# A change to a kernel

A Trainium2 kernel in Tile. Each change is traced through the code before it is run; then its result is given, and at the end why.

## The inputs

From the reference program:

~~~python
D_MODEL = 1024
BATCH = 1
SEQ = 512
DEPTH = 2
N_META = 16
EXPAND = 2
D_INNER = EXPAND * D_MODEL
GLA_HEADS = 4
GLA_DK = D_INNER // 2
GLA_DV = D_INNER
GLA_HK = GLA_DK // GLA_HEADS
GLA_HV = GLA_DV // GLA_HEADS
GLA_RANK = 16
GLA_TAU = 16.0
GLA_CHUNK = 64
GLA_PROJ = 2 * GLA_DK + GLA_DV + D_INNER + GLA_RANK
DIFF_HEAD_DIM = 128
DIFF_HEADS = D_INNER // (2 * DIFF_HEAD_DIM)
DIFF_PROJ = 4 * D_INNER
DIFF_QBLOCK = 128
REL_BUCKETS = 32
REL_MAX_EXACT = 16
REL_MAX_DIST = 128
EPS = 1e-6
N_GLA = (DEPTH + 1) // 2
N_DIFF = DEPTH // 2
kernel_name = "hybrid_gla_diffattn_meta_trunk"
_drawn_inputs = setup_inputs
def setup_inputs(seed: int = 0) -> dict:
    key = jax.random.key(seed)
    ks = jax.random.split(key, 16)
    nrm = jax.random.normal
    f32 = jnp.float32
    return {
        "x": nrm(ks[0], (BATCH, SEQ, D_MODEL), f32),
        "meta": nrm(ks[1], (N_META, D_MODEL), f32),
        "g_norm": 1.0 + 0.02 * nrm(ks[2], (DEPTH, D_MODEL), f32),
        "gla_w_in": nrm(ks[3], (N_GLA, D_MODEL, GLA_PROJ), f32) * D_MODEL ** -0.5,
        "gla_w_gate_up": nrm(ks[4], (N_GLA, GLA_RANK, GLA_DK), f32) * GLA_RANK ** -0.5,
        "gla_b_gate": 0.1 * nrm(ks[5], (N_GLA, GLA_DK), f32),
        "gla_gnorm": 1.0 + 0.02 * nrm(ks[6], (N_GLA, D_INNER), f32),
        "gla_w_out": nrm(ks[7], (N_GLA, D_INNER, D_MODEL), f32) * D_INNER ** -0.5,
        "diff_w_in": nrm(ks[8], (N_DIFF, D_MODEL, DIFF_PROJ), f32) * D_MODEL ** -0.5,
        "diff_lam": 0.1 * nrm(ks[9], (N_DIFF, 4, DIFF_HEAD_DIM), f32),
        "diff_gnorm": 1.0 + 0.02 * nrm(ks[10], (N_DIFF, 2 * DIFF_HEAD_DIM), f32),
        "diff_w_out": nrm(ks[11], (N_DIFF, D_INNER, D_MODEL), f32) * D_INNER ** -0.5,
        "rel_bias": 0.5 * nrm(ks[12], (REL_BUCKETS, DIFF_HEADS), f32),
        "g_final": 1.0 + 0.02 * nrm(ks[13], (D_MODEL,), f32),
    }
def setup_inputs(seed=0):
    import zlib
    import numpy as np
    out = dict(_drawn_inputs(seed))
    spreads = {}
    factors = {'gla_gnorm': 4.768, 'diff_gnorm': 8.0, 'g_final': 2.746}
    for name, (base, spread) in spreads.items():
        noise = np.random.default_rng([zlib.crc32(name.encode()), seed]).standard_normal(out[name].shape)
        drawn = base * np.exp(spread * noise) if base else spread * noise
        out[name] = __import__('jax').numpy.asarray(drawn.astype(out[name].dtype))
    for name, factor in factors.items():
        out[name] = (out[name] * factor).astype(out[name].dtype)
    return out
~~~

## The kernel

This version passes the check below. Parts that the changes do not touch are left out, as marked.

~~~python
import math
from collections import deque
from contextlib import ExitStack
import numpy as np
import concourse.bass as bass
import concourse.tile as tile
from concourse import mybir
from concourse._compat import with_exitstack
F32 = mybir.dt.float32
F32R = mybir.dt.float32r
I32 = mybir.dt.int32
AF = mybir.ActivationFunctionType
ALU = mybir.AluOpType
AX = mybir.AxisListType
PSUM = bass.MemoryType.PSUM
P = 128
D = 1024
NM = 16
M3 = 96
NR = 512
L = NM + NR
DI = 2048
KT = D // P
HT = L // 2
G_HEADS, G_HK, G_HV = 4, 256, 512
D_HEADS = 8
RANK = 16
EPS = 1e-6
LAM_INIT = 0.8 - 0.6 * math.exp(-0.3)
NEG = -1.0e30
DECAY_LIMIT = -60.0
NBUCK = 32
TLEN = 656
MASKS = ("diag", 1, 2, 4, 8, 16, 32, 64)
def shape_constants():
    ident = np.eye(P, dtype=np.float32)
    j, i = np.arange(P)[:, None], np.arange(P)[None, :]
    tri = (j <= i).astype(np.float32)
    levels = [ident]
    for s in MASKS[1:]:
        same = (j // (2 * s)) == (i // (2 * s))
# ... lines 42 to 48 left out
    for t in range(TLEN):
# ... lines 50 to 54 left out
        else:
            large = 16 + int(math.log(n / 16.0) / math.log(8.0) * 16 + 1e-9)
            hot[min(large, NBUCK - 1), t] = 1.0
    return {"ident": ident, "tri": tri, "levels": np.stack(levels), "hot": hot, "short": short}
class Weaver:
    def __init__(self):
        self.queue, self.late, self.left = deque(), [], 0.0
    def add(self, gen, us=0.0):
        self.queue.append(gen)
        self.left += us
        return gen
    def defer(self, us, fn):
        self.late.append([us, fn])
    def spent(self, us):
        for d in self.late:
            d[0] -= us
        while self.late and self.late[0][0] <= 0:
            self.late.pop(0)[1]()
    def fill(self, us):
        while us > 0 and self.queue:
            try:
                c = next(self.queue[0])
            except StopIteration:
                self.queue.popleft()
                continue
            us -= c
            self.left -= c
            self.spent(c)
    def finish(self, gen=None):
        while self.queue and (gen is None or gen in self.queue):
            self.fill(0.1)
    def settle(self):
        while self.late:
            if self.queue:
                self.fill(0.1)
            else:
                self.late.pop(0)[1]()
class Weights:
    def __init__(self, load, split):
        self.load, self.split = load, split
        self.todo, self.raws, self.ready = deque(), deque(), deque()
    def want(self, key, subs):
        for i, sub in enumerate(subs):
            self.todo.append((key if i == 0 else None, sub))
    def preload(self):
        self.raws.append(self.load(*self.todo[0][0]))
    def ahead(self):
        if self.todo:
            key, sub = self.todo.popleft()
            if key is not None:
                self.raw = self.raws.popleft() if self.raws else self.load(*key)
                nxt = next((k for k, _ in self.todo if k is not None), None)
                if nxt is not None:
                    self.raws.append(self.load(*nxt))
            self.ready.append(self.split(self.raw, *sub))
    def take(self):
        if not self.ready:
            self.ahead()
        w = self.ready.popleft()
        if not self.ready:
            self.ahead()
        return w
@with_exitstack
def trunk(ctx, tc, x, meta, g_norm, gla_w_in, gla_w_gate_up, gla_b_gate, gla_gnorm, gla_w_out,
          diff_w_in, diff_lam, diff_gnorm, diff_w_out, rel_bias, g_final,
          c_ident, c_tri, c_levels, c_hot, c_short, out):
    nc = tc.nc
    act, dve, pe, pool, sp = nc.scalar, nc.vector, nc.tensor, nc.gpsimd, nc.sync
    ctx.enter_context(tc.manual_schedule(engines={mybir.EngineType.PE}))
    x = x[0]
    g_w_in, g_w_up, g_b, g_gn, g_w_out = (
        gla_w_in[0], gla_w_gate_up[0], gla_b_gate, gla_gnorm[0], gla_w_out[0])
    d_w_in, d_lam, d_gn, d_w_out = diff_w_in[0], diff_lam[0], diff_gnorm[0], diff_w_out[0]
    cp = ctx.enter_context(tc.tile_pool(name="cp", bufs=1))
    wp = ctx.enter_context(tc.tile_pool(name="wp", bufs=2))
    dp = ctx.enter_context(tc.tile_pool(name="dp", bufs=2, space=bass.MemoryType.DRAM))
    pp_pool = ctx.enter_context(tc.tile_pool(name="pp", bufs=2, space=PSUM))
    ps_pool = ctx.enter_context(tc.tile_pool(name="ps", bufs=4, space=PSUM))
    xp = ctx.enter_context(tc.tile_pool(name="xp", bufs=1))
    kp = ctx.enter_context(tc.tile_pool(name="kp", bufs=1))
    uid = [0]
    def T(p, shape, dt, tag, **kw):
        uid[0] += 1
        return p.tile(shape, dt, tag=tag, name=f"{tag}_{uid[0]}", **kw)
    def pp_tile():
        return T(pp_pool, [P, 2, 512], F32, "pp")
    def ps_tile():
        return T(ps_pool, [P, 512], F32, "ps")
    def h2(t):
        return t.rearrange("p (a b) -> p a b", a=2)
    def split(hi, lo, src, scale=None):
        if scale is None:
            act.activation(hi, src, AF.Copy)
            dve.tensor_tensor(lo, src, hi.bitcast(F32), op=ALU.subtract)
        else:
            act.activation(hi, src, AF.Copy, scale=scale)
            dve.scalar_tensor_tensor(lo, src, scale, hi.bitcast(F32), op0=ALU.mult, op1=ALU.subtract)
    def load_w(w, r0, nk, c0):
        ncol = 2048 // nk
        t = T(wp, [P, nk, ncol], F32, "raw")
        sp.dma_start(t, w[r0:r0 + nk * P, c0:c0 + ncol].rearrange("(k p) c -> p k c", p=P))
        return t
    def split_w(raw, ca, into=None):
        nk, ncol = raw.shape[1], raw.shape[2] // 2
        wh, wl = into() if into else [T(wp, [P, nk, ncol], F32R, tag) for tag in ("wh", "wl")]
        for ks in (slice(0, nk // 2), slice(nk // 2, nk)):
            split(wh[:, ks, :], wl[:, ks, :], raw[:, ks, ca:ca + ncol])
        return wh, wl
    W = Weaver()
    ws = Weights(load_w, split_w)
    def mm3(ps, a, b, first=True, last=True):
        pairs = ((a[0], b[0]), (a[0], b[1]), (a[1], b[0]))
        for n, (l, r) in enumerate(pairs):
            pe.matmul(ps, l, r, start=first and n == 0, stop=last and n == 2)
    def split3(dst, src, lo, scale=None):
        kw = {} if scale is None else {"scale": scale}
        hi = dst[:32].bitcast(F32)
        act.activation(dst[:32], src, AF.Copy, **kw)
        act.activation(dst[96 - lo:128 - lo], src, AF.Copy, **kw)
        if scale is None:
            dve.tensor_tensor(dst[lo:lo + 32], src, hi, op=ALU.subtract)
        else:
            dve.scalar_tensor_tensor(dst[lo:lo + 32], src, scale, hi, op0=ALU.mult, op1=ALU.subtract)
    def project(w, xs, n0, nn, banks, ks=range(KT)):
        (wh, wl), (xh, xl) = w, xs
        nk = wh.shape[1]
        for k in ks:
            for n, (a, b) in enumerate(((wh, xh), (wh, xl), (wl, xh))):
                for i, bank in enumerate(banks):
                    pe.matmul(bank, a[:, k, :], b[:, k, n0 + i * nn:n0 + (i + 1) * nn],
                              start=k == 0 and n == 0, stop=k == nk - 1 and n == 2)
            yield 3 * len(banks) * max(nn / 2400.0, 0.107)
    def run(gen):
        for _ in gen:
            pass
    def rstd_of(dst, ss, n, np_=P):
        dve.tensor_scalar(dst, ss, 1.0 / n, EPS, op0=ALU.mult, op1=ALU.add)
        pool.tensor_tensor(dst, dst, mhalf[:np_, :dst.shape[1]], op=ALU.pow)
    BLK = [(0, NM)] + [(NM + P * b, P) for b in range(4)]
    class Head:
        pass
    xh = T(xp, [P, KT, L], F32R, "xh")
    xl = T(xp, [P, KT, L], F32R, "xl")
    xs = (xh, xl)
    b_all = T(kp, [P, KT, L], F32, "keep")
    gctx = ctx.enter_context(ExitStack())
    hp = gctx.enter_context(tc.tile_pool(name="hp", bufs=1))
    hT = T(hp, [P, KT, L], F32, "hT")
    gp = gctx.enter_context(tc.tile_pool(name="gp", bufs=1))
    tp = gctx.enter_context(tc.tile_pool(name="tp", bufs=5))
    def tmp():
        return T(tp, [P, L], F32, "t")
    ones = cp.tile([P, P], F32, name="ones")
    dve.memset(ones, 1.0)
    one1 = ones[:, 0:1]
    mhalf = cp.tile([P, 8], F32, name="mhalf")
    dve.memset(mhalf, -0.5)
    warm = ps_tile()
    for _ in range(12):
        pe.matmul(warm[:, :P], ones, ones, start=True, stop=True)
    ident = cp.tile([P, P], F32, name="ident")
    sp.dma_start(ident, c_ident)
    xt = []
    rows34 = cp.tile([34, P], F32, name="rows34")
    for b, tag in enumerate(("S", "qs", "ks", "qsh", "qsl")):
        t0, n = BLK[b]
        t = T(gp, [P, D], F32, tag)
        sp.dma_start(t[:n], meta if b == 0 else x[(b - 1) * P:b * P])
        xt.append(t)
        if b == 1:
            sp.dma_start(rows34[:16], g_norm.rearrange("l (k p) -> (l k) p", p=P))
            sp.dma_start(rows34[16:32], g_gn.rearrange("(k p) -> k p", p=P))
            sp.dma_start(rows34[32:34], d_gn.rearrange("(k p) -> k p", p=P))
    glr_raw = T(gp, [P, KT, RANK], F32, "a0")
    sp.dma_start(glr_raw, g_w_in[:, 6144:6160].rearrange("(k p) c -> p k c", p=P))
    def want_cols(w, cols):
        for c in cols:
            ws.want((w, 0, KT, c), [(0,), (P,)])
    want_cols(g_w_in, [2048, 2048 + 256])
    ws.preload()
    wup = T(gp, [P, D], F32, "S1")
    dve.memset(wup, 0.0)
    for r in (0, 32, 64):
        sp.dma_start(wup[r:r + RANK], g_w_up)
    for r in (16, 80):
        sp.dma_start(wup[r:r + 1], g_b)
    tri = cp.tile([P, P], F32, name="tri")
    sp.dma_start(tri, c_tri)
    short = cp.tile([32, NM + 2], F32, name="short")
    sp.dma_start(short, c_short)
    act.preload_act_table_set("natural_log_exp_and_others")
    glr = [T(gp, [P, KT, 96], F32R, tag) for tag in ("kd", "kdt0")]
    for t in glr:
        dve.memset(t.bitcast(F32), 0.0)
    gs = T(gp, [P, L], F32R, "a1")
    dve.memset(gs.bitcast(F32), 1.0)
    yt = [T(gp, [P, 4, L], F32, f"y{i}") for i in range(2)]
    xm0 = T(gp, [P, D], F32, "S0")
    sums0 = T(gp, [P, 10], F32, "sums0")
    raws = {}
    def squares(b):
        sq = T(gp, [P, D], F32, "z")
        n = BLK[b][1]
        act.activation(sq[:n], xt[b][:n], AF.Square, accum_out=sums0[:n, b:b + 1])
    def factor(b):
        n = BLK[b][1]
        rstd_of(sums0[:n, 5 + b:6 + b], sums0[:n, b:b + 1], D, n)
    def scaled(b):
        n = BLK[b][1]
        for i in range(2):
            o = yt[i][:, b - 1, :512] if b else xm0[:NM, i * 512:(i + 1) * 512]
            dve.tensor_scalar(o, xt[b][:n, i * 512:(i + 1) * 512], sums0[:n, 5 + b:6 + b], None, op0=ALU.mult)
    def raw_turn(b):
        n = BLK[b][1]
        raws[b] = [ps_tile().rearrange("p (k c) -> p k c", k=4) for _ in range(2)]
        for i, pt in enumerate(raws[b]):
            for k in range(4):
                pe.transpose(pt[:, k, :n], xt[b][:n, (4 * i + k) * P:(4 * i + k + 1) * P], ident[:n, :n])
    def raw_copy(b, i, eng):
        t0, n = BLK[b]
        o, pt = hT[:, 4 * i:4 * i + 4, t0:t0 + n], raws[b][i][:, :, :n]
        if eng is act:
            act.activation(o, pt, AF.Copy)
        else:
            dve.tensor_copy(o, pt)
    def turned(b, ks):
        for k in ks:
            pe.transpose(pts[k][:, (b - 1) * P:b * P], yt[k // 4][:, b - 1, k % 4 * P:(k % 4 + 1) * P], ident)
    with tc.manual_schedule(engines={mybir.EngineType.Activation, mybir.EngineType.DVE}):
        squares(0)
        factor(0)
        scaled(0)
        raw_turn(1)
        squares(1)
        pm = ps_tile()
        pe.transpose(pm[:, KT * NM:KT * NM + 34], rows34, ident[:34, :34])
        gains = cp.tile([P, 34], F32, name="gains")
        dve.tensor_copy(gains, pm[:, KT * NM:KT * NM + 34])
        g_sb = gains[:, :16].rearrange("p (l k) -> p l k", l=2)
        gn_sb, dg_sb = gains[:, 16:32], gains[:, 32:34]
        factor(1)
        pm = pm[:, :KT * NM].rearrange("p (k m) -> p k m", k=KT)
        for k in range(KT):
            pe.transpose(pm[:, k, :], xm0[:NM, k * P:(k + 1) * P], ident[:NM, :NM])
        raw_copy(1, 0, dve)
        squares(2)
        scaled(1)
        raw_copy(1, 1, act)
        xm = tmp()[:, :KT * NM].rearrange("p (k m) -> p k m", k=KT)
        dve.tensor_tensor(xm, pm, g_sb[:, 0, :].unsqueeze(2).to_broadcast([P, KT, NM]), op=ALU.mult)
        factor(2)
        squares(3)
        raw_turn(2)
        pq = [pp_tile() for _ in range(2)]
        pts = [pq[k // 2][:, k % 2, :] for k in range(4)]
        turned(1, range(4))
        split(xh[:, :, :NM], xl[:, :, :NM], xm)
        scaled(2)
        raw_copy(2, 1, act)
        raw_copy(2, 0, dve)
        turned(2, range(4))
        factor(3)
        squares(4)
        raw_turn(0)
        scaled(3)
        raw_copy(0, 0, act)
        raw_copy(0, 1, act)
        turned(3, range(4))
        for c in (0, 32, 64):
            split(glr[0][:, :, c:c + RANK], glr[1][:, :, c:c + RANK], glr_raw)
        factor(4)
        scaled(4)
        turned(4, range(4))
        for k in range(KT):
            if k >= 4:
                pts.append(ps_tile())
                for b in range(1, 5):
                    turned(b, [k])
            split(xh[:, k, NM:], xl[:, k, NM:], pts[k], scale=g_sb[:, 0, k:k + 1])
    wur = T(gp, [P, D], F32R, "kdt1")
    act.activation(wur, wup, AF.Copy)
    dve.tensor_tensor(wur[64:96], wup[64:96], wur[64:96].bitcast(F32), op=ALU.subtract)
    tri16 = cp.tile([P, P], F32R, name="tri16")
    dve.tensor_scalar(tri16, tri, 1.0 / 16.0, None, op0=ALU.mult)
    def proj_full(done, xs=xs):
        w = ws.take()
        pp = pp_tile()
        yield from project(w, xs, 0, HT, [pp[:, 0, :HT], pp[:, 1, :HT]])
        done(pp[:, :, :HT])
    def q_gla_qk(hd, s):
        c = 256 * hd
        want_cols(g_w_in, [c, 1024 + c])
        def gen():
            s.qs = T(gp, [P, 2, L], F32, "qs")
            s.ks = T(gp, [P, 2, L], F32, "ks")
            for dst, sc, sign in ((s.qs, 1.0 / 16.0, 1.0), (s.ks, 1.0, -1.0)):
                for i in range(2):
                    e = tmp()
                    src = b_all[:, 2 * hd + i, :]
                    if sign < 0:
                        dve.tensor_scalar(e, src, DECAY_LIMIT, None, op0=ALU.max)
                        src = e
                    act.activation(e, src, AF.Exp, scale=sign)
                    def done(pp):
                        dve.scalar_tensor_tensor(h2(dst[:, i, :]), pp, sc, h2(e), op0=ALU.mult, op1=ALU.mult)
                    yield from proj_full(done)
        return W.add(gen())
    def to_tokens(vt, blocks, c0, one=True):
        if one:
            pq = pp_tile()
            pt, pm = pq[:, 0, :], pq[:32, 1, :P]
        else:
            pt, pm = ps_tile(), ps_tile()[:32, :P]
        pe.transpose(pm, vt[:, c0:c0 + 32], ident)
        for b, (t0, n) in enumerate(blocks[1:]):
            pe.transpose(pt[:, b * P:(b + 1) * P], vt[:, t0:t0 + n], ident)
        return pt, pm
    def q_gla_v(hd, s):
        if hd:
            want_cols(g_w_in, [2048 + 512 * hd, 2048 + 512 * hd + 256])
        def gen():
            s.vm = T(gp, [M3, 512], F32R, "vm0")
            s.v = [T(gp, [P, 4, 512], F32R, f"v{i}") for i in range(2)]
            for m in range(4):
                def done(pp, m=m):
                    vt = tmp()
                    if hd:
                        act.activation(h2(vt), pp, AF.Copy)
                    else:
                        dve.tensor_copy(h2(vt), pp)
                    def post():
                        pt, pm = to_tokens(vt, BLK, 0, hd == 0)
                        cs = slice(m * P, (m + 1) * P)
                        split(s.v[0][:, :, cs], s.v[1][:, :, cs], pt.rearrange("p (b c) -> p b c", b=4))
                        split3(s.vm[:, cs], pm, 32, short[:, NM:NM + 1])
                    W.defer(1.4, post)
                yield from proj_full(done)
        return W.add(gen())
    def gla_gate(hd, s, m, src):
        e, zg = tmp(), tmp()
        act.activation(h2(e), src, AF.Tanh, scale=0.5)
        act.activation(h2(zg), src, AF.Copy, scale=gn_sb[:, 4 * hd + m:4 * hd + m + 1])
        dve.scalar_tensor_tensor(s.z[:, m, :], e, 1.0, zg, op0=ALU.add, op1=ALU.mult)
    def q_gla_z(hd, s, half, raw=False):
        want_cols(g_w_in, [4096 + 512 * hd + 256 * half])
        def gen():
            if half == 0:
                s.z = T(gp, [P, 4, L], F32, "z")
            for m in (2 * half, 2 * half + 1):
                def done(pp, m=m):
                    if raw:
                        dve.tensor_copy(h2(s.z[:, m, :]), pp)
                    else:
                        gla_gate(hd, s, m, pp)
                yield from proj_full(done)
        return W.add(gen())
    def q_gla_out(hd, s, sink=None):
        for i in range(2):
            ws.want((g_w_out, 512 * hd, 4, 512 * i), [(0,), (256,)])
        def gen():
            for c in range(4):
                wh, wl = ws.take()
                for mm in range(2):
                    m = 2 * c + mm
                    pp = pp_tile()
                    for k in range(4):
                        for n, (a, yy) in enumerate(((wh, s.y[0]), (wh, s.y[1]), (wl, s.y[0]))):
                            for i in range(2):
                                pe.matmul(pp[:, i, :HT], a[:, k, mm * P:(mm + 1) * P], yy[k][:, i * HT:(i + 1) * HT],
                                          start=k == 0 and n == 0, stop=k == 3 and n == 2)
                        yield 0.68
                    dve.tensor_tensor(h2(hT[:, m, :]), h2(hT[:, m, :]), pp[:, :, :HT], op=ALU.add)
                    if sink is not None:
                        sink(m)
        return W.add(gen())
    heads = [Head() for _ in range(G_HEADS)]
    q_gla_v(0, heads[0])
    q_gla_z(0, heads[0], 0, raw=True)
    pg = pp_tile()
    for k, _ in enumerate(project(glr, xs, 0, HT, [pg[:96, 0, :HT], pg[:96, 1, :HT]])):
        if k >= 4:
            W.fill(0.6)
    gh = T(gp, [P, L], F32R, "a0")
    act.activation(h2(gs[0:RANK]), pg[0:RANK, :, :HT], AF.Copy)
    dve.tensor_copy(h2(gs[64:64 + RANK]), pg[64:64 + RANK, :, :HT])
    act.activation(h2(gh[32:32 + RANK]), pg[32:32 + RANK, :, :HT], AF.Copy)
    dve.tensor_tensor(h2(gs[32:32 + RANK]), pg[32:32 + RANK, :, :HT], h2(gh[32:32 + RANK]).bitcast(F32), op=ALU.subtract)
    for b in (3, 4):
        raw_turn(b)
        raw_copy(b, 0, dve)
        raw_copy(b, 1, act)
    lgs = {}
    def decay_u(b):
        t0, n = BLK[b]
        e = T(gp, [P, D], F32, ("qs", "ks")[b % 2])
        lh = T(gp, [P, D], F32R, ("qsh", "S", "y0")[b % 3])
        ll = T(gp, [P, D], F32R, ("qsl", "S0", "y1")[b % 3])
        pus = [ps_tile() for _ in range(2)]
        for i, pu in enumerate(pus):
            pe.matmul(pu[:n], gs[:, t0:t0 + n], wur[:, 512 * i:512 * (i + 1)], start=True, stop=True)
            act.activation(e[:n, 512 * i:512 * (i + 1)], pu[:n], AF.Abs)
        act.activation(e[:n], e[:n], AF.Exp, scale=-1.0)
        act.activation(e[:n], e[:n], AF.Ln, bias=one1[:n])
        for i, pu in enumerate(pus):
            ei = e[:n, 512 * i:512 * (i + 1)]
            dve.scalar_tensor_tensor(ei, pu[:n], 0.0, ei, op0=ALU.min, op1=ALU.subtract)
        split(lh[:n], ll[:n], e[:n])
        lgs[b] = lh, ll
    def decay_sum(b):
        t0, n = BLK[b]
        lh, ll = lgs.pop(b)
        for i in range(2):
            pb = ps_tile().rearrange("p (k c) -> p k c", k=4)
            for k in range(4):
                cs = slice((4 * i + k) * P, (4 * i + k + 1) * P)
                pe.matmul(pb[:, k, :n], lh[:n, cs], tri16[:n, :n], start=True, stop=False)
                pe.matmul(pb[:, k, :n], ll[:n, cs], tri16[:n, :n], start=False, stop=True)
            dve.tensor_copy(b_all[:, 4 * i:4 * i + 4, t0:t0 + n], pb[:, :, :n])
    for b, us in enumerate((2.4, 4, 2.2, 2.2, 2.2, 0, 0)):
        if b < 5:
            decay_u(b)
            W.fill(us)
        if b >= 2:
            decay_sum(b - 2)
            W.fill((0, 0, 2.2, 2.2, 2.2, 3.5, 0)[b])
    eL = T(hp, [P, KT, 5], F32, "eL")
    act.activation(eL, b_all[:, :, NM - 1::P], AF.Exp)
    fl = T(hp, [P, 2], F32, "fl")
    dve.tensor_scalar(gn_sb, gn_sb, 0.5, None, op0=ALU.mult)
    dve.tensor_reduce(fl[:, 0:1], b_all[:, :, NM - 1::P], axis=AX.XY, op=ALU.min)
    dve.tensor_scalar(fl[:, 1:2], fl[:, 0:1], DECAY_LIMIT, None, op0=ALU.is_lt)
    W.fill(2.0)
    pf = ps_tile()
    pe.matmul(pf[0:1, 0:1], fl[:, 1:2], one1, start=True, stop=True)
    fi = T(hp, [1, 1], I32, "fi")
    dve.tensor_copy(fi, pf[0:1, 0:1])
    bdr = T(dp, [D_HEADS, TLEN], F32, "bdr")
    lam = cp.tile([P, 1], F32, name="lam")
    dgs = cp.tile([P, 2], F32, name="dgs")
    def second_layer_setup():
        tab = T(cp, [NBUCK + 1, D_HEADS], F32, "tab")
        dve.memset(tab, NEG)
        sp.dma_start(tab[:NBUCK], rel_bias)
        n = TLEN // 2
        hots = [tmp(), tmp()]
        for i in range(2):
            sp.dma_start(hots[i][:NBUCK + 1, :n], c_hot[:, i * n:(i + 1) * n])
        W.fill(4.0)
        for i in range(2):
            hot, bsb = hots[i], tmp()
            ps = ps_tile()
            pe.matmul(ps[:D_HEADS, :n], tab, hot[:NBUCK + 1, :n], start=True, stop=True)
            dve.tensor_copy(bsb[:D_HEADS, :n], ps[:D_HEADS, :n])
            sp.dma_start(bdr[:, i * n:(i + 1) * n], bsb[:D_HEADS, :n])
        lamb, lt = tmp()[:, :4 * P].rearrange("p (a b) -> p a b", a=4), tmp()[:, :2 * P].rearrange("p (a b) -> p a b", a=2)
        sp.dma_start(lamb, d_lam.partition_broadcast(P))
        dve.tensor_tensor(lt, lamb[:, 0::2, :], lamb[:, 1::2, :], op=ALU.mult)
        lam2 = T(cp, [P, 2], F32, "lam2")
        dve.tensor_reduce(lam2, lt, axis=AX.X, op=ALU.add)
        act.activation(lam2, lam2, AF.Exp)
        dve.tensor_tensor(lam, lam2[:, 0:1], lam2[:, 1:2], op=ALU.subtract)
        dve.tensor_scalar(lam, lam, LAM_INIT, None, op0=ALU.add)
        dve.tensor_scalar(dgs, dg_sb, 0.5 * (1.0 - LAM_INIT), None, op0=ALU.mult)
    def steep_scores(hd, s):
        qk = T(gp, [P, 2, L], F32, "qsh")
        acc = tmp()
        dve.memset(acc, 0.0)
        for i in range(2):
            bt = b_all[:, 2 * hd + i, :]
            for which in range(2):
                c = 1024 * which + 256 * hd + i * P
                raw = T(gp, [P, KT, P], F32, "S")
                sp.dma_start(raw, g_w_in[:, c:c + P].rearrange("(k p) c -> p k c", p=P))
                wt = [T(gp, [P, KT, P], F32R, f"S{j}") for j in range(2)]
                split(wt[0], wt[1], raw)
                pt = [ps_tile()[:, :HT] for _ in range(2)]
                run(project(wt, xs, 0, HT, pt))
                for j in range(2):
                    dve.tensor_scalar(qk[:, which, j * HT:(j + 1) * HT], pt[j], 1.0 / 16.0 if which == 0 else 1.0, None, op0=ALU.mult)
            e = tmp()
            for t0, n in BLK[:4]:
                dve.tensor_tensor(e[:, t0:t0 + n], bt[:, t0:t0 + n],
                                  bt[:, t0 + n - 1:t0 + n].to_broadcast([P, n]), op=ALU.subtract)
            act.activation(e[:, :400], e[:, :400], AF.Exp, scale=-1.0)
            dve.tensor_tensor(s.kd[:, i, :], qk[:, 1, :400], e[:, :400], op=ALU.mult)
            for lv, half in enumerate(MASKS):
                mk = T(tp, [P, P], F32, "mk", bufs=1)
                sp.dma_start(mk, c_levels[lv])
                for t0, n, nb in ((0, NM, 1), (NM, NR, 4)):
                    if half == "diag":
                        qe, ke = qk[:, 0, t0:t0 + n], qk[:, 1, t0:t0 + n]
                    else:
                        if 2 * half > n:
                            continue
                        g = 2 * half
                        e, ket = tmp(), tmp()
                        bv = bt[:, t0:t0 + n].rearrange("p (a g) -> p a g", g=g)
                        dve.tensor_tensor(e[:, :n].rearrange("p (a g) -> p a g", g=g), bv,
                                          bv[:, :, half - 1:half].to_broadcast([P, n // g, g]), op=ALU.subtract)
                        act.activation(e[:, :n], e[:, :n], AF.Abs)
                        act.activation(e[:, :n], e[:, :n], AF.Exp, scale=-1.0)
                        dve.tensor_tensor(ket[:, :n], qk[:, 1, t0:t0 + n], e[:, :n], op=ALU.mult)
                        dve.tensor_tensor(e[:, :n], qk[:, 0, t0:t0 + n], e[:, :n], op=ALU.mult)
                        qe, ke = e[:, :n], ket[:, :n]
                    ps = ps_tile()
                    c = n // nb
                    for b in range(nb):
                        pe.matmul(ps[:c, b * c:(b + 1) * c], ke[:, b * c:(b + 1) * c], qe[:, b * c:(b + 1) * c],
                                  start=True, stop=True)
                    r = tmp()
                    dve.tensor_tensor(r[:c, :n].rearrange("p (b c) -> p b c", b=nb),
                                      ps[:c, :n].rearrange("p (b c) -> p b c", b=nb),
                                      mk[:c, :c].unsqueeze(1).to_broadcast([c, nb, c]), op=ALU.mult)
                    dve.tensor_tensor(acc[:c, t0:t0 + n], acc[:c, t0:t0 + n], r[:c, :n], op=ALU.add)
        split(s.a[0], s.a[1], acc[:, NM:])
        pm = ps_tile()[:32, :NM]
        pe.matmul(pm, ident[:NM, :32], acc[:NM, :NM], start=True, stop=True)
        split3(s.am, pm, 64)
    def gla_scores(hd, s):
        s.a = [T(gp, [P, NR], F32R, f"a{i}") for i in range(2)]
        s.kd = T(gp, [P, 2, 400], F32, "kd")
        for i in range(2):
            dve.tensor_scalar(s.kd[:, i, :NM], s.ks[:, i, :NM], eL[:, 2 * hd + i, 0:1], None, op0=ALU.mult)
            dve.tensor_tensor(s.kd[:, i, NM:].rearrange("p (b c) -> p b c", b=3),
                              s.ks[:, i, NM:400].rearrange("p (b c) -> p b c", b=3),
                              eL[:, 2 * hd + i, 1:4].unsqueeze(2).to_broadcast([P, 3, P]), op=ALU.mult)
        s.am = T(gp, [M3, NM], F32R, "am")
        pm = ps_tile()[:32, :NM]
        for i in range(2):
            pe.matmul(pm, s.ks[:, i, :32], s.qs[:, i, :NM], start=i == 0, stop=i == 1)
        r = tmp()
        dve.tensor_tensor(r[:32, :NM], pm, short[:, :NM], op=ALU.mult)
        split3(s.am, r[:32, :NM], 64)
        ps = ps_tile()
        for b in range(4):
            cs = slice(NM + b * P, NM + (b + 1) * P)
            for i in range(2):
                pe.matmul(ps[:, b * P:(b + 1) * P], s.ks[:, i, cs], s.qs[:, i, cs], start=i == 0, stop=i == 1)
        r = tmp()[:, :NR]
        dve.tensor_tensor(r.rearrange("p (b c) -> p b c", b=4), ps.rearrange("p (b c) -> p b c", b=4),
                          tri.unsqueeze(1).to_broadcast([P, 4, P]), op=ALU.mult)
        split(s.a[0], s.a[1], r)
    def gla_ready(hd, s):
        s.q2 = [T(gp, [P, 2, L], F32R, t) for t in ("qsh", "qsl")]
        for i in range(2):
            split(s.q2[0][:, i, :], s.q2[1][:, i, :], s.qs[:, i, :])
        s.k2 = [T(gp, [P, 3, 256], F32R, f"kdt{i}") for i in range(2)]
        s.km = T(gp, [M3, 256], F32R, "km")
        s.an = T(gp, [M3, P], F32R, "an")
        km, pa = tmp(), ps_tile()[:32, :P]
        for i in range(2):
            pe.matmul(pa, s.kd[:, i, :32], s.qs[:, i, NM:NM + P], start=i == 0, stop=i == 1)
            dve.tensor_scalar(km[:, i * 32:(i + 1) * 32], s.kd[:, i, :32], eL[:, 2 * hd + i, 1:2], None, op0=ALU.mult)
        split3(s.an, pa, 64)
        W.fill(1.3)
        for i in range(2):
            pt, pm = ps_tile(), ps_tile()[:32, :P]
            cs = slice(i * P, (i + 1) * P)
            pe.transpose(pm, km[:, i * 32:(i + 1) * 32], ident)
            for b, (t0, n) in enumerate(BLK[1:4]):
                pe.transpose(pt[:, b * P:(b + 1) * P], s.kd[:, i, t0:t0 + n], ident)
            split3(s.km[:, cs], pm, 64)
            split(s.k2[0][:, :, cs], s.k2[1][:, :, cs], pt[:, :384].rearrange("p (b c) -> p b c", b=3))
    def gla_blocks(hd, s, fill, last):
        s.y = None
        S = T(gp, [P, 2, 512], F32, "S")
        def val(b):
            return [t[:, b - 1, :] for t in s.v]
        def update(b):
            t0, n = BLK[b]
            for i in range(2):
                pS = ps_tile()
                cs = slice(i * P, (i + 1) * P)
                mm3(pS, [t[:, b - 1, cs] for t in s.k2], val(b), True, b > 1)
                if b == 1:
                    pe.matmul(pS, s.km[:, cs], s.vm, start=False, stop=True)
                    dve.tensor_copy(S[:, i, :], pS)
                else:
                    dve.scalar_tensor_tensor(S[:, i, :], S[:, i, :], eL[:, 2 * hd + i, b:b + 1], pS,
                                             op0=ALU.mult, op1=ALU.add)
        def state():
            s.S = [T(gp, [P, 2, 512], F32R, f"S{i}") for i in range(2)]
            for i in range(2):
                split(s.S[0][:, i, :], s.S[1][:, i, :], S[:, i, :])
        def output(b):
            t0, n = BLK[b]
            po = ps_tile()
            if b == 0:
                pe.matmul(po[:NM], s.am, s.vm, start=True, stop=True)
            else:
                mm3(po, [t[:, t0 - NM:t0 - NM + P] for t in s.a], val(b), True, False)
                if b == 1:
                    pe.matmul(po, s.an, s.vm, start=False, stop=True)
                for i in range(2 if b > 1 else 0):
                    mm3(po, [t[:, i, t0:t0 + n] for t in s.q2], [t[:, i, :] for t in s.S], False, i == 1)
            on = tmp()[:, :512]
            st = T(tp, [P, 2], F32, "st")
            act.activation(on[:n], po[:n], AF.Square, accum_out=st[:n, 0:1])
            rstd_of(st[:n, 1:2], st[:n, 0:1], G_HV, n)
            act.activation(on[:n], po[:n], AF.Copy, scale=st[:n, 1:2])
            return on
        def take_y():
            if not last:
                y = [T(gp, [P, 4, L], F32R, f"y{i}") for i in range(2)]
                return [[t[:, m, :] for m in range(4)] for t in y], [(0, 4, y[0], y[1])]
            qk = [T(gp, [P, 2, L], F32R, tag) for tag in ("qs", "ks")]
            hi = [qk[m // 2][:, m % 2:m % 2 + 1, :] for m in range(4)]
            lo = [T(gp, [P, 1, L], F32R, "kd"), T(tp, [P, 1, L], F32R, "t"),
                  T(gp, [P, 1, L], F32R, "vm0"), T(gp, [P, 1, L], F32R, "vm1")]
            return [[t[:, 0, :] for t in hi], [t[:, 0, :] for t in lo]], [(m, m + 1, hi[m], lo[m]) for m in range(4)]
        def rows(b, on):
            t0, n = BLK[b]
            if b == 0:
                s.y, s.groups = take_y()
            pt = ps_tile()
            for m in range(4):
                pe.transpose(pt[:, m * n:(m + 1) * n], on[:n, m * P:(m + 1) * P], ident[:n, :n])
            y = tmp()[:, :512].rearrange("p (m c) -> p m c", m=4)
            dve.tensor_tensor(y[:, :, :n], pt[:, :4 * n].rearrange("p (m c) -> p m c", m=4),
                              s.z[:, :, t0:t0 + n], op=ALU.mult)
            for m0, m1, hi, lo in s.groups:
                split(hi[:, :, t0:t0 + n], lo[:, :, t0:t0 + n], y[:, m0:m1, :n])
        prev = None
        for b in range(5):
            if 0 < b < 4:
                update(b)
            W.fill(fill)
            if prev is not None:
                rows(b - 1, prev)
            prev = output(b)
            if 0 < b < 4:
                state()
            W.fill(fill)
        W.fill(2.0 if last else 1.0)
        rows(4, prev)
    W.finish()
    first = q_gla_qk(0, heads[0])
    q_gla_z(0, heads[0], 1, raw=True)
    W.finish(first)
    W.settle()
    steep = nc.values_load(fi[0:1, 0:1], min_val=0, max_val=P)
    for hd in range(G_HEADS):
        s = heads[hd]
        last = hd == G_HEADS - 1
        if hd:
# ... lines 700 to 706 left out
            else:
                W.fill(4.0)
        gla_scores(hd, s)
        W.fill(4.0)
        W.settle()
        with tc.If(steep > 0):
            steep_scores(hd, s)
        W.fill(2.0)
        gla_ready(hd, s)
        W.finish()
        W.settle()
        if hd == 0:
            for m in range(4):
                gla_gate(0, s, m, h2(s.z[:, m, :]))
        if not last:
            q_gla_qk(hd + 1, heads[hd + 1])
# ... lines 723 to 725 left out
        W.finish()
    xh2 = T(xp, [P, KT, L], F32R, "xh")
    xl2 = T(xp, [P, KT, L], F32R, "xl")
    xs2 = (xh2, xl2)
    hacc = T(kp, [P, 4, D], F32, "keep")
# ... lines 731 to 733 left out
    def boundary(m):
        split(xh2[:, m, :], xl2[:, m, :], hT[:, m, :], scale=g_sb[:, 1, m:m + 1])
        def post():
            if m % 4 == 0:
                pms[m // 4] = ps_tile()
            mc = m % 4 * P
            pt = ps_tile()
            for b in range(4):
                pe.transpose(pt[:, b * P:(b + 1) * P], hT[:, m, NM + b * P:NM + (b + 1) * P], ident)
            pe.transpose(pms[m // 4][:NM, mc:mc + P], hT[:, m, :NM], ident)
            act.activation(hacc[:, :, m * P:(m + 1) * P], pt.rearrange("p (b c) -> p b c", b=4), AF.Copy)
            if m % 4 == 3:
                i = m // 4
                for b in range(5):
                    n = BLK[b][1]
                    src = hacc[:, b - 1, 512 * i:512 * (i + 1)] if b else pms[i][:NM, :]
                    act.activation(tmp()[:n, :512], src, AF.Square, accum_out=sums[:n, i, b:b + 1])
        W.defer(2.6, post)
    def want_diff(c):
        ws.want((d_w_in, 0, KT, c), [(0,), (P,)])
    q_gla_out(G_HEADS - 1, s, boundary)
    want_diff(3 * DI)
    W.finish()
    z0 = pp_tile()
    zw = [ws.take(), ws.take()]
    for part in (range(6), range(6, KT)):
        for i in range(2):
            for c in project(zw[i], xs2, NM, NR, [z0[:, i, :]], part):
                W.spent(c)
    W.settle()
    gctx.close()
    ep = ctx.enter_context(tc.tile_pool(name="ep", bufs=2))
    gfin = T(ep, [P, D], F32, "gfin", bufs=1)
    sp.dma_start(gfin, g_final.partition_broadcast(P))
    def bias_tile(hd):
        t = T(ep, [P, L], F32, "T")
        row = bdr[hd:hd + 1, :]
        src = bass.AP(row.tensor, row.offset, [[1, P], [1, L]])
        sp.dma_start(t, src)
        return t
# ... lines 774 to 793 left out
    def bias_tile(hd):
        t = T(ep, [P, L], F32, "T")
        row = bdr[hd:hd + 1, :]
        src = bass.AP(row.tensor, row.offset, [[1, P], [1, L]])
        sp.dma_start(t, src)
        return t
    RBLK = [(NR, NM)] + [(NR - P * (j + 1), P) for j in range(4)]
    def proj_real(done):
        pp = pp_tile()
        for i in range(2):
            yield from project(ws.take(), xs2, NM, NR, [pp[:, i, :]])
        done(pp)
    def gate(s, pp):
        zt = T(ep, [P, 2, NR], F32, "zt", bufs=1)
        dve.tensor_tensor(zt, pp, rb[:, NM:].unsqueeze(1).to_broadcast([P, 2, NR]), op=ALU.mult)
        s.z = T(ep, [P, 2, NR], F32, "z")
        act.activation(s.z, zt, AF.Tanh, scale=0.5)
        for m in range(2):
            act.activation(zt[:, m, :], zt[:, m, :], AF.Copy, scale=dgs[:, m:m + 1])
        dve.scalar_tensor_tensor(s.z, s.z, 1.0, zt, op0=ALU.add, op1=ALU.mult)
    def q_diff_z(hd, s):
        want_diff(3 * DI + 256 * hd)
        return W.add(proj_real(lambda pp: gate(s, pp)), 10.4)
# ... lines 817 to 825 left out
                def done(pp, m=m):
                    vt = T(ep, [P, L], F32, "t", bufs=3)
                    dve.tensor_tensor(h2(vt[:, ::-1]), pp, h2(rb), op=ALU.mult)
                    def post():
                        pt, pm = to_tokens(vt, RBLK, L - 32)
                        cs = slice(m * P, (m + 1) * P)
                        split3(s.vm[:, cs], pm, 32, short[:, NM + 1:NM + 2])
                        split(s.v[0][:, :, cs], s.v[1][:, :, cs], pt.rearrange("p (b c) -> p b c", b=4))
                    W.defer(1.4, post)
# ... lines 835 to 838 left out
                def done(pp, i=i):
                    kt = T(ep, [P, L], F32, "t", bufs=3)
                    dve.tensor_tensor(h2(kt[:, ::-1]), pp, h2(rb), op=ALU.mult)
                    split(s.k[0][:, i, :], s.k[1][:, i, :], kt)
                yield from proj_full(done, xs2)
            def done_q(pp):
                s.q = [T(ep, [P, 2, NR], F32R, f"q{i}", bufs=1) for i in range(2)]
                split(s.q[0], s.q[1], pp)
            yield from proj_real(done_q)
        return W.add(gen(), 32.0)
    def diff_steps(hd, s, ys):
# ... lines 850 to 872 left out
        def turn(r):
            b, a = r.b, r.p[0]
            pt, pm = ps_tile(), ps_tile()
            for j in range(b + 1):
                pe.transpose(pt[:, j * P:(j + 1) * P], a[:, j * P:(j + 1) * P], ident)
            pe.transpose(pm[:32, :P], a[:, r.nk - 32:r.nk], ident)
            r.am = T(ep, [M3, P], F32R, "am")
            r.aT = [T(ep, [P, 512], F32R, f"aT{i}") for i in range(2)]
            w = (b + 1) * P
            split(r.aT[0][:, :w], r.aT[1][:, :w], pt[:, :w])
            split3(r.am, pm[:32, :P], 64)
        def values(r):
            b = r.b
            po = ps_tile()[:, :256]
            for j in range(b + 1):
                mm3(po, [r.aT[i][:, j * P:(j + 1) * P] for i in range(2)],
                    [s.v[i][:, b - j, :] for i in range(2)], j == 0, False)
            pe.matmul(po, r.am, s.vm, start=False, stop=True)
            r.on = T(ep, [P, 256], F32, "on")
            act.activation(r.on, po, AF.Square, accum_out=r.st[:, 6:7])
            rstd_of(r.st[:, 7:8], r.st[:, 6:7], 256)
            act.activation(r.on, po, AF.Copy, scale=r.st[:, 7:8])
        def rows(r):
            pt = ps_tile()
            for m in range(2):
                pe.transpose(pt[:, m * P:(m + 1) * P], r.on[:, m * P:(m + 1) * P], ident)
            y = T(ep, [P, 2, P], F32, "yt")
            cs = slice(r.ta, r.ta + P)
            dve.tensor_tensor(y, pt[:, :256].rearrange("p (m c) -> p m c", m=2), s.z[:, :, cs], op=ALU.mult)
            split(ys[0][:, :, cs], ys[1][:, :, cs], y)
        R = {}
        def A(b):
            R[b] = scores(b)
        return A, lambda b: turn(R[b]), lambda b: values(R[b]), lambda b: rows(R[b])
    def want_last(hd):
        t = []
        def into(c):
            if not t:
                t.extend(T(xp, [P, 4, D], F32R, tag) for tag in ("xh", "xl"))
            return [u[:, :, c:c + 256] for u in t]
        for i in range(2):
            ws.want((d_w_out, 256 * hd, 4, 512 * i), [(c, lambda c=512 * i + c: into(c)) for c in (0, 256)])
        return t
# ... lines 916 to 918 left out
        def gen():
            for c in range(4):
                wh, wl = ws.take()
                pp = pp_tile().rearrange("p a (b c) -> p (a b) c", b=2)
                for b in range(4):
                    for k in range(4):
                        y = [t[:, k % 2, b * P:(b + 1) * P] for t in yp[k // 2]]
                        mm3(pp[:, b, :], y, [wh[:, k, :], wl[:, k, :]], k == 0, k == 3)
                    yield 1.3
                hc = hacc[:, :, 256 * c:256 * (c + 1)]
                dve.tensor_tensor(hc, hc, pp, op=ALU.add)
# ... lines 930 to 955 left out
        def finish(i, cs):
            hc = hacc[:, b, cs]
            dve.tensor_tensor(hc, hc, ps[i], op=ALU.add)
            act.activation(o[:, cs], hc, AF.Square, accum_out=st[:, i:i + 1])
            if b == 0:
                dve.tensor_tensor(hg[:, cs], hc, gfin[:, cs], op=ALU.mult)
        return part
    W.left = 0.0
# ... lines 964 to 997 left out
    for _ in range(4):
# ... lines 999 to 1021 left out
_INS = ["x", "meta", "g_norm", "gla_w_in", "gla_w_gate_up", "gla_b_gate", "gla_gnorm", "gla_w_out",
        "diff_w_in", "diff_lam", "diff_gnorm", "diff_w_out", "rel_bias", "g_final"]
def build(shapes):
    import concourse.bacc as bacc
    nc = bacc.Bacc("TRN2", target_bir_lowering=False, num_devices=1)
    args = [nc.dram_tensor(f"in_{n}_dram", shp, F32, kind="ExternalInput").ap() for n, shp in shapes]
    args.append(nc.dram_tensor("out_0_dram", (1, NR, D), F32, kind="ExternalOutput").ap())
    with tile.TileContext(nc) as tc:
        trunk(tc, *args)
    return nc
def arrays_of(inputs):
    arrays = {n: np.ascontiguousarray(inputs[n]) for n in _INS}
    arrays.update(shape_constants())
    return arrays
def kernel(**inputs):
    from concourse.bass_utils import run_bass_kernel_spmd
    arrays = arrays_of(inputs)
    nc = build([(n, a.shape) for n, a in arrays.items()])
    r = run_bass_kernel_spmd(nc, [{f"in_{n}_dram": a for n, a in arrays.items()}], core_ids=[0])
    return r.results[0]["out_0_dram"]
~~~

## The check

Each version is built for the chip and then run in the instruction-level simulator with its race detector on. The run must end, and the outputs must be finite and agree with the reference within bounds. A version can fail by a data race, a semaphore race, a deadlock, NaN or inf, wrong values, a read of memory that it has not written, or a refusal by the build. The simulator fills memory that was never written with NaN and refuses most reads of bytes that still belong to an earlier tile. Tile gives a tile its slot at its first write; tiles of one tag take their slots in the order in which the code first writes them, while other ready work may be reordered; a deadlock over slots is found when the kernel is built.

## Change 1, to the kernel above

~~~diff
--- before.py
+++ after.py
@@ -210,21 +210,21 @@
     mhalf = cp.tile([P, 8], F32, name="mhalf")
     dve.memset(mhalf, -0.5)
     warm = ps_tile()
-    for _ in range(12):
-        pe.matmul(warm[:, :P], ones, ones, start=True, stop=True)
+    def warm_up(n):
+        for _ in range(n):
+            pe.matmul(warm[:, :P], ones, ones, start=True, stop=True)
+    warm_up(10)
     ident = cp.tile([P, P], F32, name="ident")
     sp.dma_start(ident, c_ident)
     xt = []
-    rows34 = cp.tile([34, P], F32, name="rows34")
+    grows = T(gp, [16, P], F32, "vm0")
     for b, tag in enumerate(("S", "qs", "ks", "qsh", "qsl")):
         t0, n = BLK[b]
         t = T(gp, [P, D], F32, tag)
         sp.dma_start(t[:n], meta if b == 0 else x[(b - 1) * P:b * P])
         xt.append(t)
-        if b == 1:
-            sp.dma_start(rows34[:16], g_norm.rearrange("l (k p) -> (l k) p", p=P))
-            sp.dma_start(rows34[16:32], g_gn.rearrange("(k p) -> k p", p=P))
-            sp.dma_start(rows34[32:34], d_gn.rearrange("(k p) -> k p", p=P))
+        if b == 2:
+            sp.dma_start(grows, g_norm.rearrange("l (k p) -> (l k) p", p=P))
     glr_raw = T(gp, [P, KT, RANK], F32, "a0")
     sp.dma_start(glr_raw, g_w_in[:, 6144:6160].rearrange("(k p) c -> p k c", p=P))
     def want_cols(w, cols):
@@ -242,6 +242,10 @@
     sp.dma_start(tri, c_tri)
     short = cp.tile([32, NM + 2], F32, name="short")
     sp.dma_start(short, c_short)
+    gn_sb = cp.tile([P, 16], F32, name="gn_sb")
+    sp.dma_start(gn_sb, g_gn.rearrange("(k p) -> p k", p=P))
+    dg_sb = cp.tile([P, 2], F32, name="dg_sb")
+    sp.dma_start(dg_sb, d_gn.rearrange("(k p) -> p k", p=P))
     act.preload_act_table_set("natural_log_exp_and_others")
     glr = [T(gp, [P, KT, 96], F32R, tag) for tag in ("kd", "kdt0")]
     for t in glr:
@@ -259,9 +263,9 @@
     def factor(b):
         n = BLK[b][1]
         rstd_of(sums0[:n, 5 + b:6 + b], sums0[:n, b:b + 1], D, n)
-    def scaled(b):
+    def scaled(b, halves=range(2)):
         n = BLK[b][1]
-        for i in range(2):
+        for i in halves:
             o = yt[i][:, b - 1, :512] if b else xm0[:NM, i * 512:(i + 1) * 512]
             dve.tensor_scalar(o, xt[b][:n, i * 512:(i + 1) * 512], sums0[:n, 5 + b:6 + b], None, op0=ALU.mult)
     def raw_turn(b):
@@ -286,56 +290,49 @@
         scaled(0)
         raw_turn(1)
         squares(1)
-        pm = ps_tile()
-        pe.transpose(pm[:, KT * NM:KT * NM + 34], rows34, ident[:34, :34])
-        gains = cp.tile([P, 34], F32, name="gains")
-        dve.tensor_copy(gains, pm[:, KT * NM:KT * NM + 34])
-        g_sb = gains[:, :16].rearrange("p (l k) -> p l k", l=2)
-        gn_sb, dg_sb = gains[:, 16:32], gains[:, 32:34]
         factor(1)
-        pm = pm[:, :KT * NM].rearrange("p (k m) -> p k m", k=KT)
+        pm = ps_tile()[:, :KT * NM].rearrange("p (k m) -> p k m", k=KT)
         for k in range(KT):
             pe.transpose(pm[:, k, :], xm0[:NM, k * P:(k + 1) * P], ident[:NM, :NM])
         raw_copy(1, 0, dve)
         squares(2)
         scaled(1)
+        factor(2)
         raw_copy(1, 1, act)
-        xm = tmp()[:, :KT * NM].rearrange("p (k m) -> p k m", k=KT)
-        dve.tensor_tensor(xm, pm, g_sb[:, 0, :].unsqueeze(2).to_broadcast([P, KT, NM]), op=ALU.mult)
-        factor(2)
-        squares(3)
-        raw_turn(2)
         pq = [pp_tile() for _ in range(2)]
         pts = [pq[k // 2][:, k % 2, :] for k in range(4)]
         turned(1, range(4))
-        split(xh[:, :, :NM], xl[:, :, :NM], xm)
+        raw_turn(2)
+        squares(3)
         scaled(2)
+        factor(3)
+        turned(2, range(4))
+        warm_up(3)
+        scaled(3)
+        turned(3, range(4))
+        squares(4)
+        factor(4)
+        pt = ps_tile()
+        pe.transpose(pt[:, :16], grows, ident[:16, :16])
+        g_sb = cp.tile([P, 2, KT], F32, name="g_sb")
+        dve.tensor_copy(g_sb, pt[:, :16].rearrange("p (l k) -> p l k", l=2))
+        xm = tmp()[:, :KT * NM].rearrange("p (k m) -> p k m", k=KT)
+        dve.tensor_tensor(xm, pm, g_sb[:, 0, :].unsqueeze(2).to_broadcast([P, KT, NM]), op=ALU.mult)
+        raw_copy(2, 0, act)
         raw_copy(2, 1, act)
-        raw_copy(2, 0, dve)
-        turned(2, range(4))
-        factor(3)
-        squares(4)
-        raw_turn(0)
-        scaled(3)
-        raw_copy(0, 0, act)
-        raw_copy(0, 1, act)
-        turned(3, range(4))
-        for c in (0, 32, 64):
-            split(glr[0][:, :, c:c + RANK], glr[1][:, :, c:c + RANK], glr_raw)
-        factor(4)
+        warm_up(3)
         scaled(4)
         turned(4, range(4))
+        split(xh[:, :, :NM], xl[:, :, :NM], xm)
         for k in range(KT):
             if k >= 4:
                 pts.append(ps_tile())
                 for b in range(1, 5):
                     turned(b, [k])
             split(xh[:, k, NM:], xl[:, k, NM:], pts[k], scale=g_sb[:, 0, k:k + 1])
-    wur = T(gp, [P, D], F32R, "kdt1")
-    act.activation(wur, wup, AF.Copy)
-    dve.tensor_tensor(wur[64:96], wup[64:96], wur[64:96].bitcast(F32), op=ALU.subtract)
-    tri16 = cp.tile([P, P], F32R, name="tri16")
-    dve.tensor_scalar(tri16, tri, 1.0 / 16.0, None, op0=ALU.mult)
+            if k == 1:
+                for c in (0, 32, 64):
+                    split(glr[0][:, :, c:c + RANK], glr[1][:, :, c:c + RANK], glr_raw)
     def proj_full(done, xs=xs):
         w = ws.take()
         pp = pp_tile()
@@ -430,15 +427,21 @@
     heads = [Head() for _ in range(G_HEADS)]
     q_gla_v(0, heads[0])
     q_gla_z(0, heads[0], 0, raw=True)
-    pg = pp_tile()
-    for k, _ in enumerate(project(glr, xs, 0, HT, [pg[:96, 0, :HT], pg[:96, 1, :HT]])):
-        if k >= 4:
-            W.fill(0.6)
-    gh = T(gp, [P, L], F32R, "a0")
-    act.activation(h2(gs[0:RANK]), pg[0:RANK, :, :HT], AF.Copy)
-    dve.tensor_copy(h2(gs[64:64 + RANK]), pg[64:64 + RANK, :, :HT])
-    act.activation(h2(gh[32:32 + RANK]), pg[32:32 + RANK, :, :HT], AF.Copy)
-    dve.tensor_tensor(h2(gs[32:32 + RANK]), pg[32:32 + RANK, :, :HT], h2(gh[32:32 + RANK]).bitcast(F32), op=ALU.subtract)
+    with tc.manual_schedule(engines={mybir.EngineType.Activation, mybir.EngineType.DVE}):
+        pg = pp_tile()
+        for k, _ in enumerate(project(glr, xs, 0, HT, [pg[:96, 0, :HT], pg[:96, 1, :HT]])):
+            if k >= 4:
+                W.fill(0.6)
+        gh = T(gp, [P, L], F32R, "a0")
+        act.activation(h2(gs[0:RANK]), pg[0:RANK, :, :HT], AF.Copy)
+        dve.tensor_copy(h2(gs[64:64 + RANK]), pg[64:64 + RANK, :, :HT])
+        act.activation(h2(gh[32:32 + RANK]), pg[32:32 + RANK, :, :HT], AF.Copy)
+        dve.tensor_tensor(h2(gs[32:32 + RANK]), pg[32:32 + RANK, :, :HT], h2(gh[32:32 + RANK]).bitcast(F32), op=ALU.subtract)
+    wur = T(gp, [P, D], F32R, "kdt1")
+    act.activation(wur, wup, AF.Copy)
+    dve.tensor_tensor(wur[64:96], wup[64:96], wur[64:96].bitcast(F32), op=ALU.subtract)
+    tri16 = cp.tile([P, P], F32R, name="tri16")
+    dve.tensor_scalar(tri16, tri, 1.0 / 16.0, None, op0=ALU.mult)
     for b in (3, 4):
         raw_turn(b)
         raw_copy(b, 0, dve)
~~~

### Trace

1. The diff, in order.
- `warm_up(n)` replaces the loop of 12: 10 matmuls now, and 3 + 3 later, into `warm` (tag `ps`, 4 slots).
- `rows34` is replaced by `grows` [16, P], tag `vm0`, loaded at b == 2.
- `gn_sb` [P, 16] and `dg_sb` [P, 2] become `cp` tiles filled by DMA.
- `scaled` gains a `halves` argument.
- The prologue is reordered: `g_sb` becomes its own tile via `pt`, `pm` loses its 34 extra columns, both `raw_copy(2, ...)` calls go to ACT, and `raw_turn(0)` with its two `raw_copy(0, ...)` calls is removed. The `glr` splits move to k == 1.
- `pg`, `gh` and the `gs` copies enter a manual ACT/DVE block; `wur` and `tri16` move behind it.

2. Gains. `grows` receives 2 x 8 = 16 rows of 128, and the transpose uses `ident[:16, :16]`, giving [128, 16]. Column l*8+k matches the `(l k)` load, and `g_sb` is copied as [P, 2, 8]. Its first readers, `xm` and the scaled splits, come later. `vm0` is next used by `s.vm`, whose first write comes after the transpose has read `grows`. This closes.

3. DMA gains. `"(k p) -> p k"` gives [128, 16] and [128, 2]. Partitions are dim 0 on the SBUF side; the source steps 128 elements in its last dimension. The Trainium skill says a non-contiguous last dimension lowers to one descriptor per element: slow, but a lawful form. About 2048 elements over 16 engines is 128 each, far below 65,535. The names are written before `gla_gate`, before the 0.5 scaling of `gn_sb`, and before `second_layer_setup`.

4. Norm factors. `squares(0)`, `factor(0)`, `scaled(0)` keep their order. For b=1: squares, factor, scaled, `turned(1)`. For b=2: `squares(2)`, `factor(2)`, then `scaled(2)`. For b=3: `squares(3)`, `factor(3)`, `scaled(3)`. For b=4: `squares(4)`, `factor(4)`, `scaled(4)`, `turned(4)`. Each sum is written before its factor, and each `yt` block before its transpose.

5. Do the four `ps` slots lock up? `warm` holds one until its last `warm_up(3)`. `raw_turn(1)` takes two, `pm` the fourth. `raw_copy(1, 0)` and `raw_copy(1, 1)` free two, and `raw_turn(2)` takes them. At `pt = ps_tile()` the holders are `warm`, `pm` and the two of `raws[2]`; all four are full.
- `warm` is freed only by PE work behind `pt`, and `pm` only by `xm`, which needs `g_sb` and therefore `pt`. Those two would close a cycle.
- The `raws[2]` tiles are read by `raw_copy(2, 0, act)` and `raw_copy(2, 1, act)`. On ACT these stand behind `squares(4)`, which needs only `xt[4]` and the `z` slot that ACT's own `squares(3)` gives back. Neither needs `pt`. Though written later, they sit on another queue, so a slot comes free and `pt` proceeds. The exit is `raw_copy(2, 0, act)`.

6. Later `ps` use. After `g_sb`, `xm` and the last warm-up, `pt`, `pm` and `warm` are released. `pts[4]` to `pts[7]` need four slots, each later freed by its split. The two `pq` tiles are fully read by the splits for k = 0..3, so `pg` finds a `pp` slot.

7. Does re-warming damage data? `warm` keeps its own bank while live, and each matmul has `start=True` with no reader of the result. The `pts` banks are different tiles. Nothing is overwritten.

8. `glr` splits at k == 1. `glr` was memset earlier; columns 0..15, 32..47 and 64..79 are written before `project(glr, ...)`. `glr_raw` (tag `a0`) is then finished before `gh` takes `a0`. This closes.

9. Manual block around `pg`. `project` yields 8 times; k = 4..7 each call `W.fill(0.6)`. One weaver step costs 6 * 264/2400 = 0.66, so each fill runs one step, four of the eight in the first value projection. That needs one `pp` slot beside `pg`: two in all. `take` makes two weight splits in two `wh`/`wl` slots. No ACT or DVE instruction here awaits one behind it. `wur` is written before `decay_u` reads it, and `tri16` before `decay_sum`.

10. The removed block. Who writes `hT[:, :, 0:16]`? `raw_copy` takes `t0, n = BLK[b]`; `BLK[0]` is (0, 16). Calls that remain:
- b=1 writes columns 16..143.
- b=2 writes 144..271.
- `for b in (3, 4)` writes 272..399 and 400..527.
No printed call has b=0. `xm` is split into `xh[:, :, :NM]`, a normalised copy, and never into `hT`. The diff adds no replacement.

11. Who reads those columns first? In `q_gla_out`, `dve.tensor_tensor(h2(hT[:, m, :]), h2(hT[:, m, :]), pp[:, :, :HT], op=ALU.add)` covers all L = 528 columns. For m = 0 the first half is columns 0..263, so 0..15 are read without a writer. This is an in-place add, so it cannot serve as initialisation. The omitted lines around the head loop are unchanged; no printed line supplies a raw meta copy.

12. Does it matter downstream? The simulator's fill is NaN; NaN plus the projection remains NaN. `boundary` splits all of `hT[:, m, :]` into `xh2`/`xl2` and transposes `hT[:, m, :NM]` into the sums. The second layer's keys and values would include the meta columns, so the NaN would spread. `hT` is the first tile of `hp`, with no earlier writer shown there.

13. Weighing. The tight `ps` point closes on `raw_copy(2, 0, act)`, though with only that exit. The missing meta block of `hT` is certain on every schedule: the dropped raw copy leaves 16 columns per k unwritten. The forecast is a read of never-written memory at the first residual add, with NaN as its consequence.

Verdict before the run: it reads memory that it has not written, or goes out of bounds (chance of passing: 4 in 100).

### Result

The version read memory that it had not written, or went out of bounds.

~~~text
RuntimeError: Attempt to read data for sbuf tensor hT_4_83 (id: 9) accessed memory that's partially uninitialized
~~~

## Trying a fix

Step 10 found this fault: the message's `hT_4_83` is `hT`, partially uninitialized because columns 0 to 15 lost `raw_turn(0)` and both `raw_copy(0, ...)` calls. The late loop can supply them: `xt[0]` keeps its `S` slot until `decay_u(1)` writes `lh`, after that loop.

~~~diff
--- before.py
+++ after.py
@@ -443,5 +443,5 @@
     tri16 = cp.tile([P, P], F32R, name="tri16")
     dve.tensor_scalar(tri16, tri, 1.0 / 16.0, None, op0=ALU.mult)
-    for b in (3, 4):
+    for b in (0, 3, 4):
         raw_turn(b)
         raw_copy(b, 0, dve)
~~~

The loop now writes all 16 meta columns for the eight values of k, so the five blocks cover 528 columns. Two more `ps` tiles pass through four slots: blocks 0 and 3 can fill them, and the copies of block 0 free two for block 4 without waiting for later PE work. The crowded prologue stays as it was built. The remaining risk is a later fault that the first one hid, or a slot order changed by left-out lines. Chance of passing: 90 in 100.

The patched version passed the check.

The run confirms that the meta columns of `hT` were the one fault the check met; the patched version was not run on a chip. The patch cures it by supplying the missing data and gives up no part of the change beyond the deletion of block 0's calls. One of its copies now goes to DVE instead of ACT.

## Why change 1 failed

The deciding rule is that an in-place add may read memory only after it has been written. It comes from the stated check. Before the change, `raw_turn(0)`, `raw_copy(0, 0, act)` and `raw_copy(0, 1, act)` protected the residual add in `q_gla_out`.

A chip would be harmed too: the code would add the projection to whatever SBUF held there, and the meta columns feed the second layer.

The trace in hindsight. The forecast was right, and by the real cause. Step 10 decided it by listing the blocks that still reach `raw_copy`; step 11 added that an in-place add cannot initialise its operand. The ranges 16..143, 144..271, 272..399 and 400..527, the 0.66 per weaver step and the 16 rows of `grows` all recount.

The result also settles step 5's doubt as far as the build: the version was built and ran, so Tile found no slot cycle. Step 11 rested partly on left-out lines around the head loop. The message and the pass of the patched version together bear out that nothing there filled the missing columns before the read. The spread of NaN in step 12 was not seen, since the simulator stopped at the read.

To carry over. When a reordering of a prologue deletes calls made per block, list for each destination tile the blocks still written and compare them with the full span that later instructions read; an in-place add counts as a read. A normalised copy of the same rows in another tile does not replace the raw one.
